# A change to a kernel

A Trainium2 kernel in Tile for eight cores. Each change is traced through the code before it is run; then its result is given, and at the end why.

## The inputs

From the reference program:

~~~python
D_MODEL = 1024
BATCH = 1
SEQ = 256
DEPTH = 1
HEAD_DIM = 64
N_NSA_HEADS = 8
N_NSA_KV = 2
NSA_REP = N_NSA_HEADS // N_NSA_KV
N_FOX_HEADS = 4
N_SB_HEADS = 4
D_NSA = N_NSA_HEADS * HEAD_DIM
D_FOX = N_FOX_HEADS * HEAD_DIM
D_SB = N_SB_HEADS * HEAD_DIM
D_MIX = D_NSA + D_FOX + D_SB
N_NSA_BRANCH = 3
CMP_LEN = 32
CMP_STRIDE = 16
CMP_HIDDEN = 128
SEL_LEN = 64
SEL_TOPK = 16
WINDOW = 512
Q_BLOCK = 128
N_EXPERTS = 32
TOP_K = 4
D_EXPERT = D_MODEL
SWIGLU_LIMIT = 7.0
SWIGLU_ALPHA = 1.702
MOE_BLOCK = 256
DEEPNORM_ALPHA = (2 * DEPTH) ** 0.25
DEEPNORM_BETA = (8 * DEPTH) ** -0.25
LN_EPS = 1e-5
RMS_EPS = 1e-6
NEG_INF = -1e30
FORGET_BIAS_INIT = 3.0
COL_NSA_Q = D_NSA
COL_NSA_KV = N_NSA_BRANCH * 2 * N_NSA_KV * HEAD_DIM
COL_NSA_GATE = N_NSA_BRANCH * N_NSA_HEADS
COL_FOX_QKV = 3 * D_FOX
COL_FOX_F = N_FOX_HEADS
COL_SB_QKV = 3 * D_SB
OFF_NSA_KV = COL_NSA_Q
OFF_NSA_GATE = OFF_NSA_KV + COL_NSA_KV
OFF_FOX_QKV = OFF_NSA_GATE + COL_NSA_GATE
F32 = jnp.float32
~~~

The reference program's inputs, by name, type and shape, before any split over the cores:

~~~text
x: bfloat16 [1, 256, 1024]
w_in: bfloat16 [1, 1024, 2844]
b_in: bfloat16 [1, 2844]
cmp_pos_k: bfloat16 [1, 32, 64]
cmp_pos_v: bfloat16 [1, 32, 64]
cmp_w1_k: bfloat16 [1, 2048, 128]
cmp_w2_k: bfloat16 [1, 128, 64]
cmp_w1_v: bfloat16 [1, 2048, 128]
cmp_w2_v: bfloat16 [1, 128, 64]
g_out: bfloat16 [1, 1024]
w_out: bfloat16 [1, 1024, 1024]
ln1_g: bfloat16 [1, 1024]
ln1_b: bfloat16 [1, 1024]
router_w: bfloat16 [1, 1024, 32]
router_b: bfloat16 [1, 32]
w_gate_up: bfloat16 [1, 32, 1024, 2048]
b_gate_up: bfloat16 [1, 32, 2048]
w_down: bfloat16 [1, 32, 1024, 1024]
b_down: bfloat16 [1, 32, 1024]
ln2_g: bfloat16 [1, 1024]
ln2_b: bfloat16 [1, 1024]
~~~

## The kernel

This version passes the check below. Parts that the changes do not touch are left out, as marked.

~~~python
import contextlib
import numpy as np
import concourse.tile as tile
from concourse import bass, mybir
F = mybir.dt.float32
H = mybir.dt.float16
B = mybir.dt.bfloat16
ALU = mybir.AluOpType
ACT = mybir.ActivationFunctionType
AX = mybir.AxisListType
GROUP = [list(range(8))]
ALPHA = 2.0 ** 0.25
NEG = -1e30
CAP = 128
def input_shard_spec():
    ax = ("core_a", "core_b", "hbm")
    return {
        "w_gate_up": (None, ax, None, None),
        "w_down": (None, ax, None, None),
        "b_gate_up": (None, ax, None),
        "cmp_w1_k": (None, ("core_b", "hbm"), None),
        "cmp_w1_v": (None, ("core_b", "hbm"), None),
        "cmp_pos_k": (None, ("core_b", "hbm"), None),
        "cmp_pos_v": (None, ("core_b", "hbm"), None),
    }
# ... lines 26 to 54 left out
def kernel(tc, ins, outs):
    nc = tc.nc
    V, A, G, T, S = nc.vector, nc.scalar, nc.gpsimd, nc.tensor, nc.sync
# ... lines 58 to 64 left out
    P = stack.enter_context(tc.sbuf_pool(name="const", bufs=1))
    WP = stack.enter_context(tc.sbuf_pool(name="wexp", bufs=3))
    att = contextlib.ExitStack()
    Q1 = att.enter_context(tc.sbuf_pool(name="att", bufs=1))
    xs = Q1.tile([128, 2, 1024], B, name="xs", tag="t4a")
# ... lines 70 to 75 left out
    NW = 13 * 64 + 28
    W = Q1.tile([128, 8, NW], B, name="W")
    (KC, VC, FQ, SQ, FK, SK, Q, KS, KW, VS, VW, FV, SV) = range(13)
    def offs(p):
        return {
            KC: 512 + (p // 4) * 64, VC: 640 + (p // 4) * 64, KS: 768 + (p // 4) * 64, VS: 896 + (p // 4) * 64,
            KW: 1024 + (p // 4) * 64, VW: 1152 + (p // 4) * 64, Q: p * 64,
            FQ: 1304 + (p // 2) * 64, FK: 1560 + (p // 2) * 64, FV: 1816 + (p // 2) * 64,
            SQ: 2076 + (p // 2) * 64, SK: 2332 + (p // 2) * 64, SV: 2588 + (p // 2) * 64,
        }
    os_ = offs(pid)
    def wload(blk):
        S.dma_start(out=W[:, :, blk * 64:blk * 64 + 64], in_=w_in[:, bass.ds(os_[blk], 64)].rearrange("(k p) c -> p k c", p=128))
    wload(KC)
    wload(VC)
    w1 = Q1.tile([128, 2, 4, 128], B, name="w1")
# ... lines 92 to 99 left out
    idx = P.tile([128, 128], F, name="idx")
    G.iota(idx[:], pattern=[[1, 128]], base=0, channel_multiplier=0, allow_small_or_imprecise_dtypes=True)
    pidx = P.tile([128, 1], F, name="pidx")
    G.iota(pidx[:], pattern=[[0, 1]], base=0, channel_multiplier=1, allow_small_or_imprecise_dtypes=True)
    identB = P.tile([128, 128], B, name="identB")
    V.tensor_scalar(out=identB[:], in0=idx[:], scalar1=pidx[:], scalar2=None, op0=ALU.is_equal)
    cft = P.tile([128, C_END], F, name="cft")
    G.dma_start(out=cft[:], in_=d_cf[bass.ds(pid_g, 1)].rearrange("a p c -> p (a c)"))
    brow = Q1.tile([1, NW], B, name="brow")
# ... lines 109 to 116 left out
    BO = {KC: 0, VC: 64, KS: 128, VS: 192, KW: 256, VW: 320, FQ: 384, FK: 448, FV: 512, SQ: 576, SK: 640, SV: 704, Q: 768}
    posr = Q1.tile([4, 2, 128], B, name="posr")
    for i, nm in enumerate(("k", "v")):
        G.dma_start(out=posr[:, i, :], in_=ins["cmp_pos_" + nm][0].rearrange("l d -> (l d)").rearrange("(l p) -> l p", p=128))
    w2 = Q1.tile([128, 2, 64], B, name="w2")
    for i, nm in enumerate(("k", "v")):
        G.dma_start(out=w2[:, i, :], in_=ins["cmp_w2_" + nm][0])
    natr = Q1.tile([128, 256], H, name="natr")
    G.iota(natr[:], pattern=[[16, 2], [32, 8], [1, 16]], base=0, channel_multiplier=0, allow_small_or_imprecise_dtypes=True)
    i32r = Q1.tile([128, 128], H, name="i32r")
    G.iota(i32r[:], pattern=[[0, 4], [1, 32]], base=0, channel_multiplier=0, allow_small_or_imprecise_dtypes=True)
    CM = cft[:, C_CM:C_CM + 32].rearrange("p (h n) -> p h n", h=2)
    ANYV, S01, S2 = cft[:, C_ANY:C_ANY + 2], cft[:, C_S01:C_S01 + 2], cft[:, C_S2:C_S2 + 2]
    OHG, OHF, G01 = cft[:, C_OHG:C_OHG + 8], cft[:, C_OHF:C_OHF + 4], cft[:, C_G01:C_G01 + 2]
    identH = P.tile([128, 128], H, name="identH")
    US = P.tile([128, 128], H, name="US")
    IOTA = P.tile([128, 128], H, name="IOTA")
    UT = Q1.tile([128, 2, 256], H, name="UT")
    NL = Q1.tile([128, 2, 256], H, name="NL")
    M = Q1.tile([128, 2, 256], B, name="M")
    MOWN = Q1.tile([128, 256], B, name="MOWN")
    SBM = Q1.tile([128, 256], B, name="SBM")
    BLKt = P.tile([128, 128], F, name="BLK")
    SEL = P.tile([128, 2, 32], H, name="SEL")
    kaug = {nm: Q1.tile([128, 256], H, name="ka_" + nm) for nm in ("ks", "kw")}
    ones = P.tile([128, 256], H, name="ones")
    G.memset(ones[:], 1.0)
    eps = P.tile([128, 2], F, name="eps")
    G.memset(eps[:, 0:1], 1e-6)
    G.memset(eps[:, 1:2], 1e-5)
    qa = Q1.tile([128, 256], H, name="qa")
    G.memset(qa[64:128, :], 1.0)
    fqa = Q1.tile([128, 128], H, name="fqa")
    fka = Q1.tile([128, 256], H, name="fka")
    sqa = Q1.tile([128, 128], H, name="sqa")
    ska = Q1.tile([128, 256], H, name="ska")
# ... lines 153 to 156 left out
    kcn = Q1.tile([64, 2, 288], H, name="kcn")
    G.memset(kcn[:, :, 256:288], 0.0)
    WA = Q1.tile([128, 1024], B, name="WA")
    WB = Q1.tile([64, 1024], B, name="WB")
# ... lines 161 to 164 left out
    rw = Q1.tile([128, 8, 32], B, name="rw")
    S.dma_start(out=rw[:], in_=ins["router_w"][0].rearrange("(k p) e -> p k e", p=128))
    gA = P.tile([128, 1], B, name="gA")
    gB = P.tile([64, 1], B, name="gB")
    go = ins["g_out"][0].unsqueeze(1)
    xo = Q1.tile([128, 256], B, name="xo")
    lnr = P.tile([4, 4, 256], B, name="lnr")
    rb = P.tile([32, 32], B, name="rb")
    bdn = Q1.tile([32, 1024], B, name="bdn")
    bgr = P.tile([64, 128], B, name="bgr")
    def pool_loads():
        G.dma_start(out=gA[0:64], in_=go[bass.ds(pid_g * 64, 64)])
        G.dma_start(out=gA[64:128], in_=go[bass.ds(512 + (pid_g // 2) * 64, 64)])
        G.dma_start(out=gB[:], in_=go[bass.ds(768 + (pid_g // 2) * 64, 64)])
        G.dma_start(out=bgr[:], in_=ins["b_gate_up"][0].rearrange("e (c p) -> (e c) p", p=128))
        for j in range(4):
            G.dma_start(out=xo[32 * j:32 * j + 32, :], in_=x[bass.ds(pid_g * 32, 32), 256 * j:256 * j + 256])
        for i, nm in enumerate(("ln1_g", "ln1_b", "ln2_g", "ln2_b")):
            G.dma_start(out=lnr[:, i, :], in_=ins[nm].rearrange("o (j c) -> (o j) c", j=4))
        G.dma_start(out=rb[:], in_=ins["router_b"][0:1, :].to_broadcast([32, 32]))
        G.dma_start(out=bdn[:], in_=ins["b_down"][0])
    wg, wd, last = [], [], []
    def chain(ins_):
        last.append(ins_)
        if len(last) > 4:
            tc.add_manual_dep(ins_.ins, last[-5].ins.name, mybir.DependencyInfo(mybir.DependencyClass.Sync, mybir.DependencyReason.DATA), reason="throttle")
    def load_wg(pool, e, **kw):
        t = pool.tile([128, 8, 2048], B, name="wg", **kw)
        for q in (0, 1024, 512, 1536):
            for k in range(0, 8, 2):
                chain(S.dma_start(out=t[:, k:k + 2, q:q + 512], in_=wgu_d[e, k * 128:(k + 2) * 128, q:q + 512].rearrange("(k p) c -> p k c", p=128)))
        wg.append(t)
    def load_wd(pool, e, **kw):
        t = pool.tile([128, 8, 1024], B, name="wd", **dict(dict(tag="wd"), **kw))
        for k in range(8):
            n, f = (k % 2, k - k % 2) if e == 3 else (k // 4, 2 * (k % 4))
            chain(S.dma_start(out=t[:, f:f + 2, n * 512:n * 512 + 512], in_=wdn_d[e, f * 128:(f + 2) * 128, n * 512:n * 512 + 512].rearrange("(f p) c -> p f c", p=128)))
        wd.append(t)
# ... lines 203 to 208 left out
    PS = psc.enter_context(tc.psum_pool(name="ps", bufs=8))
    def ps_(dt=F, n=512):
        return PS.tile([128, n], dt, name="ps", tag="ps")
    xT = Q1.tile([128, 8, 256], B, name="xT", tag="t4b")
    for h in range(2):
# ... lines 214 to 217 left out
        for q in range(2):
            src = pt[:].rearrange("p (k s h t) -> p k s h t", k=8, s=4, h=2)[:, :, :, q, :]
            dst = xT[:].rearrange("p k (h s t) -> p k h s t", h=2, s=8)[:, :, q, 4 * h:4 * h + 4, :]
            (V.tensor_copy if q == 0 else A.copy)(dst, src)
    pairs = [(KC, VC), (FQ, SQ), (FK, SK), (Q, KS), (KW, None)]
    pb = ps_()
# ... lines 224 to 227 left out
    bcol = P.tile([128, 5], F, name="bcol")
    V.tensor_copy(bcol[0:64, :], pb[0:64, 0:5])
    V.tensor_copy(bcol[64:128, 0:4], pb[64:128, 0:4])
    def project(j):
        pj = ps_()
        lo, n = pairs[j][0] * 64, 128 if pairs[j][1] is not None else 64
        for k in range(8):
            T.matmul(pj[0:n, 0:256], lhsT=W[:, k, lo:lo + n], rhs=xT[:, k, :], start=(k == 0), stop=(k == 7))
        return [(pj[64 * s:64 * s + 64, 0:256], bcol[64 * s:64 * s + 64, j:j + 1]) for s in range(2)]
    for i, (src, bc) in enumerate(project(0)):
        V.tensor_scalar(out=kcn[:, i, 0:256].rearrange("d (s h p) -> d h s p", h=2, p=16), in0=src.rearrange("d (h s p) -> d h s p", h=2, p=16),
                        scalar1=bc, scalar2=None, op0=ALU.add)
    posT = Q1.tile([128, 2, 4], B, name="posT")
# ... lines 241 to 244 left out
    kcx = Q1.tile([128, 2, 16, 4], H, name="kcx")
# ... lines 246 to 254 left out
    hidp = P.tile([128, 32], H, name="hidp")
    V.tensor_copy(hidp[:], php[:, 0:32])
    hida = P.tile([128, 8, 32], H, name="hida")
    with tc.collective(replica_groups=GROUP, shared_outs=[hida[:]], sems=1) as cc:
        cc.remote_dma_broadcast_einops(hida[:], hidp[:], remote_sem=cc.sems[0], repeat="R p f -> S p R f")
        cc.wait_inc(cc.sems[0], 16, acquire=[hida[:]])
    pool_loads()
    NATP = cft[:, C_NAT:C_NAT + 2]
    V.tensor_scalar(out=identH[:], in0=idx[:], scalar1=pidx[:], scalar2=None, op0=ALU.is_equal)
    for t in range(2):
        V.tensor_scalar(out=SBM[:, 128 * t:128 * t + 128], in0=natr[:, 0:128], scalar1=cft[:, C_SB + t:C_SB + t + 1], scalar2=NEG, op0=ALU.is_le, op1=ALU.mult)
# ... lines 266 to 268 left out
        V.tensor_scalar(out=t[0:64, :], in0=src[:, bass.ds(hq, 128)], scalar1=bc, scalar2=0.125, op0=ALU.add, op1=ALU.mult)
# ... lines 270 to 277 left out
    z1 = Q1.tile([128, 2, 128], F, name="z1", tag="z1")
    z2 = Q1.tile([128, 2, 128], F, name="z2")
    spt = Q1.tile([128, 2, 128], H, name="spt")
# ... lines 281 to 284 left out
        V.tensor_scalar(out=UT[:, t, :], in0=natr[:], scalar1=NATP[:, t:t + 1], scalar2=None, op0=ALU.is_ge)
        V.tensor_scalar(out=NL[:, t, :], in0=natr[:], scalar1=NATP[:, t:t + 1], scalar2=-1.0, op0=ALU.is_le, op1=ALU.mult)
    gn = Q1.tile([128, 2, 28], F, name="gn")
# ... lines 288 to 293 left out
    gsel = P.tile([128, 8], F, name="gsel")
    gtmp = P.tile([128, 2, 24], F, name="gtmp")
    ftm = P.tile([128, 2, 4], F, name="ftm")
    V.tensor_tensor(out=ftm[:], in0=gn[:, :, 24:28], in1=OHF.unsqueeze(1).to_broadcast([128, 2, 4]), op=ALU.mult)
    V.tensor_reduce(out=gsel[:, 6:8], in_=ftm[:], axis=AX.X, op=ALU.add)
    mx = P.tile([128, 8], F, name="mx")
    ls = P.tile([128, 8], F, name="ls")
    pr_ = Q1.tile([128, 5, 256], H, name="prob")
    (pq, bq), (pks, bks) = project(3)
    V.tensor_scalar(out=qa[0:64, :], in0=pq, scalar1=bq, scalar2=0.125, op0=ALU.add, op1=ALU.mult)
    A.activation(kaug["ks"][0:64, :], pks, ACT.Identity, bias=bks)
    lf = P.tile([128, 2, 4], F, name="lf")
# ... lines 306 to 308 left out
    V.scalar_tensor_tensor(out=spt[:], in0=zv, scalar=0.0, in1=z1[:], op0=ALU.max, op1=ALU.add)
# ... lines 310 to 312 left out
    aT = Q1.tile([128, 2, 128], H, name="aT")
    A.activation(aT[:], zv, ACT.Exp)
    V.scalar_tensor_tensor(out=lf[:, 1, 2:4], in0=gsel[:, 6:8], scalar=0.0, in1=lf[:, 1, 0:2], op0=ALU.min, op1=ALU.subtract)
    lfh = P.tile([128, 2, 2], H, name="lfh")
    V.tensor_copy(lfh[:, 0, :], lf[:, 1, 2:4])
    V.tensor_tensor(out=lfh[:, 1, :], in0=lf[:, 1, 2:4], in1=lfh[:, 0, :], op=ALU.subtract)
    V.tensor_scalar(out=MOWN[:], in0=natr[:], scalar1=cft[:, C_OWN:C_OWN + 1], scalar2=NEG, op0=ALU.is_gt, op1=ALU.mult)
    (pkw, bkw), _ = project(4)
    A.activation(kaug["kw"][0:64, :], pkw, ACT.Identity, bias=bkw)
    def scores(b, nm):
        sp = ps_()
        spv = sp[:].rearrange("p (h k) -> p h k", h=2)
        for h in range(2):
            T.matmul(spv[:, h, :], lhsT=qa[:, h * 128:h * 128 + 128], rhs=kaug[nm][:], start=True, stop=False)
            T.matmul(spv[:, h, :], lhsT=identB[:], rhs=M[:, h, :], start=False, stop=True)
        V.tensor_reduce(out=mx[:, 2 * b:2 * b + 2], in_=spv, axis=AX.X, op=ALU.max, negate=True)
        for h in range(2):
            i = 2 * b + h
            A.activation(pr_[:, i, :], spv[:, h, :], ACT.Exp, bias=mx[:, i:i + 1], accum_out=ls[:, i:i + 1])
# ... lines 332 to 337 left out
    crow = Q1.tile([1, 2, 256], H, name="crow")
    V.tensor_scalar(out=crow[:, 0, :], in0=pc[0:1, 0:256], scalar1=-1.0, scalar2=None, op0=ALU.mult)
    V.scalar_tensor_tensor(out=crow[:, 1, :], in0=pc[0:1, 0:256], scalar=-1.0, in1=crow[:, 0, :], op0=ALU.mult, op1=ALU.subtract)
    for h in range(2):
        V.tensor_scalar(out=M[:, h, :], in0=natr[:], scalar1=NATP[:, h:h + 1], scalar2=NEG, op0=ALU.is_gt, op1=ALU.mult)
    for nm in ("ks", "kw"):
        V.tensor_scalar(out=kaug[nm][64:65, :], in0=natr[64:65, :], scalar1=cft[64:65, C_SLOPE:C_SLOPE + 1], scalar2=None, op0=ALU.mult)
    scores(0, "ks")
    hid = P.tile([128, 2, 16], F, name="hid")
    hg = P.tile([128, 2, 32], F, name="hg")
    V.tensor_reduce(out=hg[:], in_=hida[:].rearrange("p (g r) n -> p g n r", g=2), axis=AX.X, op=ALU.add)
    hidf = hid[:].rearrange("p i n -> p (i n)")
    V.tensor_scalar(out=hidf, in0=hg[:, 0, :], scalar1=G01[:, 0:1], scalar2=None, op0=ALU.mult)
    V.scalar_tensor_tensor(out=hidf, in0=hg[:, 1, :], scalar=G01[:, 1:2], in1=hidf, op0=ALU.mult, op1=ALU.add)
    g1 = P.tile([128, 2, 16], F, name="g1")
    g2 = P.tile([128, 2, 16], F, name="g2")
    V.tensor_tensor(out=g1[:], in0=hid[:], in1=hid[:], op=ALU.mult)
    V.tensor_scalar(out=g1[:], in0=g1[:], scalar1=0.044715, scalar2=1.0, op0=ALU.mult, op1=ALU.add)
    V.tensor_tensor(out=g1[:], in0=g1[:], in1=hid[:], op=ALU.mult)
# ... lines 357 to 362 left out
    V.tensor_reduce(out=mx[:, 4:5], in_=sp[:, 0:256], axis=AX.X, op=ALU.max, negate=True)
    A.activation(pr_[:, 4, :], sp[:, 0:256], ACT.Exp, bias=mx[:, 4:5], accum_out=ls[:, 4:5])
    scores(1, "kw")
    vn = Q1.tile([128, 2, 256], H, name="vn")
# ... lines 367 to 373 left out
    V.tensor_scalar(out=g2[:], in0=g2[:], scalar1=1.0, scalar2=None, op0=ALU.add)
    V.reciprocal(g2[:], g2[:])
    gl = P.tile([128, 2, 16], H, name="gl")
    V.tensor_tensor(out=gl[:], in0=g2[:], in1=hid[:], op=ALU.mult)
    pk = ps_()
    T.matmul(pk[0:64, 0:16], lhsT=w2[:, 0, :], rhs=gl[:, 0, :], start=True, stop=True)
    kcmp = P.tile([64, 16], H, name="kcmp")
# ... lines 381 to 383 left out
    vcmp = P.tile([16, 64], H, name="vcmp")
    V.tensor_copy(vcmp[:], pv[0:16, 0:64])
    V.tensor_tensor(out=gtmp[:].rearrange("p h (b n) -> p (h b) n", b=3), in0=gn[:, :, 0:24].rearrange("p h (b n) -> p h b n", b=3),
                    in1=OHG.unsqueeze(1).to_broadcast([128, 6, 8]), op=ALU.mult)
    V.tensor_reduce(out=gsel[:, 0:6], in_=gtmp[:].rearrange("p h (b n) -> p (h b) n", b=3), axis=AX.X, op=ALU.add)
    gate = P.tile([128, 6], F, name="gate")
    A.activation(gate[:], gsel[:, 0:6], ACT.Exp, scale=-1.0)
    V.tensor_scalar(out=gate[:], in0=gate[:], scalar1=1.0, scalar2=None, op0=ALU.add)
    V.reciprocal(gate[:], gate[:])
    gv = gate[:].rearrange("p (h b) -> p h b", h=2)
    V.tensor_tensor(out=gv[:, :, 0:1], in0=gv[:, :, 0:1], in1=ANYV.unsqueeze(2), op=ALU.mult)
    sc = P.tile([128, 2, 16], F, name="sc")
    spc = ps_()
    for h in range(2):
        T.matmul(spc[:, h * 16:h * 16 + 16], lhsT=qa[0:64, h * 128:h * 128 + 128], rhs=kcmp[:], start=True, stop=True)
    V.tensor_tensor(out=sc[:], in0=spc[:, 0:32].rearrange("p (h n) -> p h n", h=2), in1=CM, op=ALU.add)
    mc = P.tile([128, 2], F, name="mc")
    V.tensor_reduce(out=mc[:], in_=sc[:], axis=AX.X, op=ALU.max, negate=True)
    pcm = P.tile([128, 2, 16], H, name="pcm")
    for h in range(2):
        A.activation(pcm[:, h, :], sc[:, h, :], ACT.Exp, bias=mc[:, h:h + 1], accum_out=ls[:, 5 + h:6 + h])
    coef = P.tile([128, 8], F, name="coef")
    V.reciprocal(coef[:, 0:7], ls[:, 0:7])
    for b, c0 in ((0, 5), (1, 0), (2, 2)):
        V.tensor_tensor(out=coef[:, c0:c0 + 2], in0=coef[:, c0:c0 + 2], in1=gv[:, :, b], op=ALU.mult)
    pT = Q1.tile([128, 5, 2, 128], H, name="pT")
    pvp = ps_()
    pvv = pvp[:, 0:448].rearrange("p (i d) -> p i d", d=64)
    for g_ in range(3):
        n = 2 if g_ < 2 else 1
        tp = ps_(H, 1024)
        tv = tp[:].rearrange("p (i t q) -> p i t q", i=4, t=2)
        for i in range(n):
            for kt in range(2):
                T.transpose(tv[:, i, kt, :], pr_[:, 2 * g_ + i, kt * 128:kt * 128 + 128], identH[:])
        (V.tensor_copy if g_ != 1 else A.copy)(pT[:, 2 * g_:2 * g_ + n], tv[:, 0:n])
    tp = ps_(H, 1024)
    pcT = Q1.tile([16, 2, 128], H, name="pcT")
    for h in range(2):
        T.transpose(tp[0:16, h * 128:h * 128 + 128], pcm[:, h, :], identH[:])
    V.tensor_copy(pcT[:], tp[0:16, 0:256].rearrange("p (h q) -> p h q", h=2))
    for i in range(5):
        vi = (0, 0, 1, 1, 2)[i]
        for kt in range(2):
            T.matmul(pvv[:, i, :], lhsT=pT[:, i, kt, :], rhs=vn[:, kt, vi * 64:vi * 64 + 64], start=(kt == 0), stop=(kt == 1), skip_group_check=True)
    for h in range(2):
        T.matmul(pvv[:, 5 + h, :], lhsT=pcT[:, h, :], rhs=vcmp[:], start=True, stop=True, skip_group_check=True)
    psb = ps_()
    for kt in range(2):
        T.matmul(psb[:, 0:64], lhsT=aT[:, kt, :], rhs=vn[:, kt, 192:256], start=(kt == 0), stop=(kt == 1))
    on = P.tile([128, 2, 64], F, name="on")
    onh = P.tile([128, 2, 64], H, name="onh")
    ofh = P.tile([128, 64], H, name="ofh")
    osh = P.tile([128, 64], H, name="osh")
    ss = P.tile([128, 4], F, name="ss")
    junk = Q1.tile([128, 4, 64], F, name="junk")
    for h in range(2):
        V.tensor_scalar(out=on[:, h, :], in0=pvv[:, h, :], scalar1=coef[:, h:h + 1], scalar2=None, op0=ALU.mult)
        V.scalar_tensor_tensor(out=on[:, h, :], in0=pvv[:, 2 + h, :], scalar=coef[:, 2 + h:3 + h], in1=on[:, h, :], op0=ALU.mult, op1=ALU.add)
        V.scalar_tensor_tensor(out=onh[:, h, :], in0=pvv[:, 5 + h, :], scalar=coef[:, 5 + h:6 + h], in1=on[:, h, :], op0=ALU.mult, op1=ALU.add)
        A.activation(junk[:, h, :], onh[:, h, :], ACT.Square, accum_out=ss[:, h:h + 1])
    V.tensor_scalar(out=ofh[:], in0=pvv[:, 4, :], scalar1=coef[:, 4:5], scalar2=None, op0=ALU.mult)
    V.tensor_copy(osh[:], psb[:, 0:64])
    A.activation(junk[:, 2, :], ofh[:], ACT.Square, accum_out=ss[:, 2:3])
    A.activation(junk[:, 3, :], osh[:], ACT.Square, accum_out=ss[:, 3:4])
    ssx = P.tile([128, 6], F, name="ssx")
    V.tensor_copy(ssx[:, 0:2], ss[:, 0:2])
    for f in range(2):
        V.tensor_scalar(out=ssx[:, 2 + 2 * f:4 + 2 * f], in0=S2, scalar1=ss[:, 2 + f:3 + f], scalar2=None, op0=ALU.mult)
    ssa = P.tile([128, 8, 6], F, name="ssa")
    rc = Q1.tile([128, 2, 1024], H, name="rc", tag="t4a")
    xa = P.tile([128, 2, 1024], H, name="xa")
    wm = P.tile([128, 2, 4], F, name="wm")
    col = contextlib.ExitStack()
    cc = col.enter_context(tc.collective(replica_groups=GROUP, shared_outs=[ssa[:], rc[:], xa[:], wm[:]], sems=4))
    if True:
        cc.remote_dma_broadcast_einops(ssa[:], ssx[:], remote_sem=cc.sems[0], repeat="R p f -> S p R f")
        oTA = Q1.tile([128, 256], H, name="oTA")
        oTB = Q1.tile([64, 128], H, name="oTB")
        pa, pbb = ps_(), ps_()
        for h in range(2):
            T.matmul(pa[0:64, h * 128:h * 128 + 128], lhsT=onh[:, h, :], rhs=identH[:], start=True, stop=True)
        T.matmul(pa[64:128, 0:128], lhsT=ofh[:], rhs=identH[:], start=True, stop=True)
        T.matmul(pbb[0:64, 0:128], lhsT=osh[:], rhs=identH[:], start=True, stop=True)
        V.tensor_scalar(out=oTA[0:64, :], in0=pa[0:64, 0:256], scalar1=gA[0:64], scalar2=None, op0=ALU.mult)
        V.tensor_scalar(out=oTA[64:128, 0:128], in0=pa[64:128, 0:128], scalar1=gA[64:128], scalar2=None, op0=ALU.mult)
        V.tensor_scalar(out=oTB[:], in0=pbb[0:64, 0:128], scalar1=gB[:], scalar2=None, op0=ALU.mult)
        po = {}
        for n in range(2):
            for h in range(2):
                po[h, n] = ps_()
                T.matmul(po[h, n][:], lhsT=oTA[0:64, h * 128:h * 128 + 128], rhs=WA[0:64, n * 512:n * 512 + 512], start=True, stop=True)
            po[2, n], po[3, n] = ps_(), ps_()
            T.matmul(po[2, n][:], lhsT=oTA[64:128, 0:128], rhs=WA[64:128, n * 512:n * 512 + 512], start=True, stop=True)
            T.matmul(po[3, n][:], lhsT=oTB[:], rhs=WB[:, n * 512:n * 512 + 512], start=True, stop=True)
        cc.wait_inc(cc.sems[0], 16, acquire=[ssa[:]])
    ssr = P.tile([128, 6], F, name="ssr")
    V.tensor_reduce(out=ssr[:], in_=ssa[:].rearrange("p r f -> p f r"), axis=AX.X, op=ALU.add)
    rr = P.tile([128, 6], F, name="rr")
    A.activation(ssr[:], ssr[:], ACT.Ln, scale=1.0 / 512.0, bias=eps[:, 0:1])
    A.activation(rr[:], ssr[:], ACT.Exp, scale=-0.5)
    rown = P.tile([128, 2], F, name="rown")
    rv = rr[:, 2:6].rearrange("p (a h) -> p a h", h=2)
    V.tensor_scalar(out=rown[:], in0=rv[:, :, 0], scalar1=S01[:, 0:1], scalar2=None, op0=ALU.mult)
    V.scalar_tensor_tensor(out=rown[:], in0=rv[:, :, 1], scalar=S01[:, 1:2], in1=rown[:], op0=ALU.mult, op1=ALU.add)
    mp = Q1.tile([128, 2, 1024], H, name="mp", tag="t4b")
    own = (pid_v % 2)
    for n in range(2):
        for h in range(2):
            A.activation(mp[:, h, n * 512:n * 512 + 512], po[h, n][:], ACT.Copy, scale=rr[:, h:h + 1])
    for n in range(2):
        mo = mp[:, bass.ds(own, 1), n * 512:n * 512 + 512].rearrange("p o c -> p (o c)")
        for i in range(2):
            V.scalar_tensor_tensor(out=mo, in0=po[2 + i, n][:], scalar=rown[:, i:i + 1], in1=mo, op0=ALU.mult, op1=ALU.add)
    if True:
        cc.remote_dma_broadcast_einops(rc[:], mp[:], remote_sem=cc.sems[1], rearrange="R (S p) h c -> S (R p) h c")
        V.tensor_scalar(out=US[:], in0=idx[:], scalar1=pidx[:], scalar2=None, op0=ALU.is_gt)
        G.tensor_copy(IOTA[:], idx[:])
        V.tensor_scalar(out=BLKt[:], in0=i32r[:], scalar1=cft[:, C_P32:C_P32 + 1], scalar2=1.0 / 1024.0, op0=ALU.is_equal, op1=ALU.mult)
        for h in range(2):
            V.tensor_scalar(out=SEL[:, h, :], in0=idx[:, 0:32], scalar1=cft[:, C_SEL + h:C_SEL + h + 1], scalar2=None, op0=ALU.is_equal)
        jrow = P.tile([4, 128], F, name="jrow")
        G.iota(jrow[:], pattern=[[1, 4], [0, 32]], base=0, channel_multiplier=-1, allow_small_or_imprecise_dtypes=True)
        lsel = P.tile([4, 128], B, name="lsel")
        V.tensor_scalar(out=lsel[:], in0=jrow[:], scalar1=0.0, scalar2=None, op0=ALU.is_equal)
        lnp = P.tile([128, 4, 256], B, name="lnp")
        for i in range(2):
            pln = ps_()
            T.matmul(pln[:], lhsT=lsel[:], rhs=lnr[:, 2 * i:2 * i + 2, :].rearrange("p a c -> p (a c)"), start=True, stop=True)
            A.copy(lnp[:, 2 * i:2 * i + 2, :], pln[:].rearrange("p (a c) -> p a c", a=2))
        tp = ps_(B, 1024)
        T.transpose(tp[:, 0:64], bgr[:], identB[0:64, 0:64])
        bgu = P.tile([128, 4, 16], F, name="bgu")
        V.tensor_copy(bgu[:], tp[:, 0:64].rearrange("p (e c) -> p e c", e=4))
        V.tensor_scalar(out=bgu[:, :, 8:16], in0=bgu[:, :, 8:16], scalar1=1.0, scalar2=None, op0=ALU.add)
        cc.wait_inc(cc.sems[1], 16, acquire=[rc[:]])
    def reduce_rows(rcv, ps):
        pr2 = ps()
        for j in range(4):
            for h in range(2):
                T.matmul(pr2[32 * j:32 * j + 32, 0:256], lhsT=SEL[:, h, :], rhs=rcv[:, h, 256 * j:256 * j + 256], start=(h == 0), stop=(h == 1))
        return pr2
    def layer_norm(tag, pool, ps, pr2, res, scale, gi, outs_):
        r = pool.tile([128, 256], F, name="r" + tag)
        st = P.tile([128, 8], F, name="st" + tag)
        jk = pool.tile([128, 256], F, name="jk" + tag)
        V.scalar_tensor_tensor(out=r[:], in0=res, scalar=scale, in1=pr2[:, 0:256], op0=ALU.mult, op1=ALU.add, accum_out=st[:, 0:1])
        V.scalar_tensor_tensor(out=jk[:], in0=r[:], scalar=1.0, in1=r[:], op0=ALU.mult, op1=ALU.mult, accum_out=st[:, 1:2])
        pst = ps()
        T.matmul(pst[:, 0:2], lhsT=BLKt[:], rhs=st[:, 0:2], start=True, stop=True)
        V.tensor_scalar(out=st[:, 4:5], in0=pst[:, 0:1], scalar1=pst[:, 0:1], scalar2=pst[:, 1:2], op0=ALU.mult, op1=ALU.subtract)
        A.activation(st[:, 5:6], st[:, 4:5], ACT.Ln, scale=-1.0, bias=eps[:, 1:2])
        A.activation(st[:, 6:7], st[:, 5:6], ACT.Exp, scale=-0.5)
        V.scalar_tensor_tensor(out=r[:], in0=r[:], scalar=pst[:, 0:1], in1=lnp[:, gi, :], op0=ALU.subtract, op1=ALU.mult)
        for o_ in outs_:
            V.scalar_tensor_tensor(out=o_, in0=r[:], scalar=st[:, 6:7], in1=lnp[:, gi + 1, :], op0=ALU.mult, op1=ALU.add)
    x1h = Q1.tile([128, 256], H, name="x1h")
    x1f = Q1.tile([128, 256], F, name="x1f", tag="z1")
    layer_norm("1", Q1, ps_, reduce_rows(rc, ps_), xo[:], ALPHA, 0, [x1h[:], x1f[:]])
    xinc = 0
    for j in range(4):
        xinc += cc.remote_dma_broadcast_einops(xa[:, :, 256 * j:256 * j + 256], x1h[32 * j:32 * j + 32, :], remote_sem=cc.sems[2], repeat="R (h p) c -> S (R p) h c", sizes={"h": 2, "p": 16})
    tp = ps_(H, 1024)
    for b in range(2):
        T.transpose(tp[:, b * 128:b * 128 + 128], x1h[:, b * 128:b * 128 + 128], identH[:])
    x1T = Q1.tile([128, 2, 128], H, name="x1T")
    V.tensor_copy(x1T[:], tp[:, 0:256].rearrange("p (b t) -> p b t", b=2))
    pl = ps_()
    i = 0
    for j in range(4):
        for b in range(2):
            T.matmul(pl[0:32, 0:32], lhsT=x1T[:, b, 32 * j:32 * j + 32], rhs=rw[:, 2 * j + b, :], start=(i == 0), stop=(i == 7))
            i += 1
    lg = P.tile([32, 32], F, name="lg")
    V.tensor_tensor(out=lg[:], in0=pl[0:32, 0:32], in1=rb[:], op=ALU.add)
    t8 = P.tile([32, 12], F, name="t8")
    V.max(out=t8[:, 0:8], in_=lg[:])
    V.tensor_scalar(out=t8[:, 8:9], in0=t8[:, 0:1], scalar1=-1.0, scalar2=None, op0=ALU.mult)
    ex = P.tile([32, 32], F, name="ex")
    exi = A.activation(ex[:], lg[:], ACT.Exp, bias=t8[:, 8:9])
    pre = A.preload_act_table_set("sigmoid_and_others")
    tc.add_manual_dep(pre.ins, exi.ins.name, mybir.DependencyInfo(mybir.DependencyClass.NoSync, mybir.DependencyReason.DATA), reason="order")
    wt = P.tile([32, 32], F, name="wt")
    V.scalar_tensor_tensor(out=wt[:], in0=lg[:], scalar=t8[:, 3:4], in1=ex[:], op0=ALU.is_ge, op1=ALU.mult, accum_out=t8[:, 9:10])
    V.reciprocal(t8[:, 10:11], t8[:, 9:10])
    V.tensor_scalar(out=wt[:], in0=wt[:], scalar1=t8[:, 10:11], scalar2=None, op0=ALU.mult)
    cc.remote_dma_broadcast_einops(wm[:], wt[:], remote_sem=cc.sems[3], rearrange="R (h p) (S e) -> S (R p) h e", sizes={"h": 2, "p": 16})
    cc.wait_inc(cc.sems[2], xinc, acquire=[xa[:]])
    cc.wait_inc(cc.sems[3], 16, acquire=[wm[:]])
    col.close()
    wth = P.tile([32, 32], H, name="wth")
    V.tensor_copy(wth[:], wt[:])
    tp = ps_(H, 1024)
    T.transpose(tp[0:32, 0:32], wth[:], identH[0:32, 0:32])
    wTt = P.tile([32, 32], H, name="wTt")
    V.tensor_copy(wTt[:], tp[0:32, 0:32])
    pbd = ps_()
    for j in range(4):
        T.matmul(pbd[32 * j:32 * j + 32, 0:256], lhsT=wTt[:], rhs=bdn[:, 256 * j:256 * j + 256], start=True, stop=True)
    res = P.tile([128, 256], F, name="res")
    V.scalar_tensor_tensor(out=res[:], in0=x1f[:], scalar=ALPHA, in1=pbd[:, 0:256], op0=ALU.mult, op1=ALU.add)
    att.close()
    psc.close()
    E1 = stack.enter_context(tc.sbuf_pool(name="e1", bufs=1, reuse_waits="tile"))
    EP = stack.enter_context(tc.sbuf_pool(name="ep", bufs=2, reuse_waits="tile"))
    PGU = stack.enter_context(tc.psum_pool(name="pgu", bufs=1, reuse_waits="tile"))
    PM = stack.enter_context(tc.psum_pool(name="pm", bufs=1, reuse_waits="tile"))
    load_wd(E1, 2)
    load_wg(WP, 3, tag="wg", bufs=3)
    load_wd(WP, 3, tag="wd", bufs=2)
    zer = E1.tile([128, 512], H, name="zer")
    V.memset(zer[:], 0.0)
    pgs = [PGU.tile([128, 512], F, name="pg%d" % i) for i in range(2)]
    pus = [PGU.tile([128, 512], F, name="pu%d" % i) for i in range(2)]
    pys = [PGU.tile([128, 512], F, name="py%d" % i) for i in range(2)]
    for z in pgs + pus:
        T.matmul(z[:], lhsT=zer[:, 0:128], rhs=zer[:], start=True, stop=True)
    mk = P.tile([128, 2, 4], H, name="mk")
    V.tensor_single_scalar(out=mk[:], in_=wm[:], scalar=0.0, op=ALU.is_gt)
    prk = PM.tile([128, 512], F, name="prk", tag="px", bufs=2)
    T.matmul(prk[:, 0:4], lhsT=US[:], rhs=mk[:, 0, :], start=True, stop=True)
    T.matmul(prk[:, 4:8], lhsT=US[:], rhs=mk[:, 1, :], start=True, stop=False)
    T.matmul(prk[:, 4:8], lhsT=ones[:, 0:128], rhs=mk[:, 0, :], start=False, stop=True)
    pct = PM.tile([128, 512], F, name="pct", tag="px", bufs=2)
    for h in range(2):
        T.matmul(pct[0:1, 0:4], lhsT=ones[:, 0:1], rhs=mk[:, h, :], start=(h == 0), stop=(h == 1))
    rk = P.tile([128, 2, 4], F, name="rk")
    V.tensor_scalar(out=rk[:], in0=mk[:], scalar1=-1000.0, scalar2=1000.0, op0=ALU.mult, op1=ALU.add)
    V.tensor_tensor(out=rk[:], in0=rk[:], in1=prk[:, 0:8].rearrange("p (h e) -> p h e", h=2), op=ALU.add)
    def set_shape(e):
        T.move_shape([T.shape_register(e)], [[(1, nvals[e])]])
    def dyn(eng, ap, i):
        return ap.shape_from_register(eng.shape_register(i))
    acts = [E1.tile([128, 8, CAP], B, name="act%d" % i) for i in range(2)]
    yTs = [E1.tile([128, 2, 4, CAP], H, name="yT%d" % i) for i in range(2)]
    yy = [E1.tile([128, 4, 512], H, name="yy%d" % n, tag="yy%d" % n) for n in range(2)]
    PwT = E1.tile([128, 4, 256], H, name="PwT")
    Pws = E1.tile([128, 4, 2, 128], H, name="Pws")
    xgs, Pms, pxs, ew, ptr = {}, {}, {}, {}, {}
    def one_hot(e):
        Pm = EP.tile([128, 2, CAP], B, name="Pm", bufs=4)
        for h in range(2):
            V.tensor_scalar(out=Pm[:, h, :], in0=IOTA[:], scalar1=rk[:, h, e:e + 1], scalar2=None, op0=ALU.is_equal)
        Pms[e] = Pm
    def gather(e):
        for c2 in range(2):
            px = PM.tile([128, 512], F, name="px", tag="px", bufs=2)
            for c in range(4):
                for h in range(2):
                    d0 = (4 * c2 + c) * 128
                    T.matmul(px[:, c * 128:c * 128 + 128], lhsT=xa[:, h, d0:d0 + 128], rhs=Pms[e][:, h, :], start=(h == 0), stop=(h == 1))
            pxs[e, c2] = px
        xgs[e] = EP.tile([128, 8, CAP], B, name="xg")
    def gathered(e, c2):
        (V.tensor_copy if c2 else A.copy)(xgs[e][:, 4 * c2:4 * c2 + 4, :], pxs[e, c2][:].rearrange("p (c s) -> p c s", c=4))
    def slot_weights(e):
        for h in range(2):
            G.tensor_scalar(out=Pws[:, e, h], in0=IOTA[:], scalar1=rk[:, h, e:e + 1], scalar2=wm[:, h, e:e + 1], op0=ALU.is_equal, op1=ALU.mult)
    def combine_weights():
        tp = PM.tile([128, 1024], H, name="tp", tag="px", bufs=2)
        for e in range(4):
            for h in range(2):
                T.transpose(tp[:, e * 256 + h * 128:e * 256 + h * 128 + 128], Pws[:, e, h, :], identH[:])
        A.copy(PwT[:], tp[:].rearrange("p (e t) -> p e t", e=4))
    def gate_up(e, f2):
        xg = xgs[e]
        if f2 == 0:
            ew[e] = [[EP.tile([128, 4, CAP], H, name=nm) for _ in range(2)] for nm in ("gt", "ut", "sg")]
        for u, pp in enumerate((pgs[f2], pus[f2])):
            for c in range(4):
                f0 = u * 1024 + (4 * f2 + c) * 128
                for k in range(8):
                    T.matmul(dyn(T, pp[:, c * 128:c * 128 + 128], e), lhsT=wg[e][:, k, f0:f0 + 128], rhs=dyn(T, xg[:, k, :], e), start=(k == 0), stop=(k == 7))
    def act_gate(e, f2):
        for c in range(4):
            f = 4 * f2 + c
            V.tensor_scalar(out=ew[e][0][f2][:, c, :], in0=pgs[f2][:, c * 128:c * 128 + 128], scalar1=bgu[:, e, f:f + 1], scalar2=7.0, op0=ALU.add, op1=ALU.min)
    def act_up(e, f2):
        gt, ut, sg = (ew[e][i][f2] for i in range(3))
        for c in range(4):
            f = 4 * f2 + c
            A.activation(ut[:, c, :], pus[f2][:, c * 128:c * 128 + 128], ACT.Identity, bias=bgu[:, e, 8 + f:9 + f])
        A.activation(sg[:], gt[:], ACT.Sigmoid, scale=1.702)
    def act_mul(e, f2):
        gt, ut, sg = (ew[e][i][f2] for i in range(3))
        V.tensor_scalar(out=ut[:], in0=ut[:], scalar1=8.0, scalar2=-6.0, op0=ALU.min, op1=ALU.max)
        V.tensor_tensor(out=sg[:], in0=gt[:], in1=sg[:], op=ALU.mult)
        V.tensor_tensor(out=acts[e % 2][:, 4 * f2:4 * f2 + 4, :], in0=sg[:], in1=ut[:], op=ALU.mult)
    def down(e):
        for n in range(2):
            for c in range(4):
                d0 = (4 * n + c) * 128
                for f in range(8):
                    T.matmul(dyn(T, pys[n][:, c * 128:c * 128 + 128], e), lhsT=wd[e][:, f, d0:d0 + 128], rhs=dyn(T, acts[e % 2][:, f, :], e), start=(f == 0), stop=(f == 7))
    def down_copy(e, n):
        (A.copy if n else V.tensor_copy)(yTs[e % 2][:, n], pys[n][:].rearrange("p (c s) -> p c s", c=4))
    def to_slots(e, n):
        ptr[e, n] = PM.tile([128, 512], H, name="ptr", tag="px", bufs=2)
        for c in range(4):
            T.transpose(ptr[e, n][:, c * 128:c * 128 + 128], yTs[e % 2][:, n, c, :], identH[:])
    def slots_copy(e, n):
        (A.copy if n else V.tensor_copy)(yy[n][:, e, :], ptr[e, n][:])
    acc_o = [pgs[0], pus[0], pgs[1], pus[1]]
    def combine(e, n, h, **kw):
        T.matmul(acc[2 * n + h][:], lhsT=PwT[:, e, h * 128:h * 128 + 128], rhs=yy[n][:, e, :], skip_group_check=True, **kw)
    op = E1.tile([128, 2, 1024], H, name="op", tag="s1")
    ext = E1.tile([128, 2, 1024], B, name="ext")
    def warm(n, bank):
        for _ in range(n):
            T.matmul(bank[:], lhsT=zer[:, 0:128], rhs=zer[:], start=True, stop=True)
    ET = mybir.EngineType
    def overflow():
        with tc.If(more_v[0], preferred_fallthrough_block=False):
            wgF = WP.tile([128, 8, 2048], B, name="wg", tag="wg", bufs=3)
            wdF = E1.tile([128, 8, 1024], B, name="wd", tag="wd")
            rk2 = EP.tile([128, 2, 4], F, name="rk2", bufs=1)
            V.tensor_scalar(out=rk2[:], in0=rk[:], scalar1=-float(CAP), scalar2=None, op0=ALU.add)
            (gt_, pw_), (ut_, pt_), (sg_, yf_) = ([EP.tile([128, 4, CAP], H, name=nm) for _ in range(2)] for nm in ("gt", "ut", "sg"))
            gt, ut, sg = gt_[:, 0, :], ut_[:, 0, :], sg_[:, 0, :]
            ptf, yff = pt_[:, 0:2, :].rearrange("p a s -> p (a s)"), yf_[:].rearrange("p a s -> p (a s)")
            Pm = EP.tile([128, 2, CAP], B, name="Pm", bufs=4)
            xg = EP.tile([128, 8, CAP], B, name="xg")
            ac = acts[0]
            bgc = EP.tile([128, 1, 16], F, name="bgc", bufs=1)
            for z in acc_o:
                T.matmul(z[:], lhsT=zer[:, 0:128], rhs=zer[:], start=True, stop=False, skip_group_check=True)
            with tc.For_i(0, 4) as e:
                for k in range(8):
                    S.dma_start(out=wgF[:, k, :], in_=wgu_d[bass.ds(e, 1), k * 128:(k + 1) * 128].rearrange("o p c -> (o p) c"))
                    S.dma_start(out=wdF[:, k, :], in_=wdn_d[bass.ds(e, 1), k * 128:(k + 1) * 128].rearrange("o p c -> (o p) c"))
                for h in range(2):
                    V.tensor_scalar(out=Pm[:, h, :], in0=IOTA[:], scalar1=rk2[:, h, bass.ds(e, 1)], scalar2=None, op0=ALU.is_equal)
                    V.tensor_scalar(out=pw_[:, h, :], in0=IOTA[:], scalar1=rk2[:, h, bass.ds(e, 1)], scalar2=wm[:, h, bass.ds(e, 1)], op0=ALU.is_equal, op1=ALU.mult)
                V.tensor_copy(bgc[:], bgu[:, bass.ds(e, 1), :])
                tp = PM.tile([128, 1024], H, name="tp", tag="px", bufs=2)
                for h in range(2):
                    T.transpose(tp[:, h * 128:h * 128 + 128], pw_[:, h, :], identH[:])
                V.tensor_copy(ptf, tp[:, 0:256])
                for c in range(8):
                    px = PM.tile([128, 512], F, name="px", tag="px", bufs=2)
                    for h in range(2):
                        T.matmul(px[:, 0:128], lhsT=xa[:, h, c * 128:c * 128 + 128], rhs=Pm[:, h, :], start=(h == 0), stop=(h == 1))
                    V.tensor_copy(xg[:, c, :], px[:, 0:128])
                for f in range(8):
                    for u in range(2):
                        for k in range(8):
                            f0 = u * 1024 + f * 128
                            T.matmul(pys[u][:, 0:128], lhsT=wgF[:, k, f0:f0 + 128], rhs=xg[:, k, :], start=(k == 0), stop=(k == 7))
                    V.tensor_scalar(out=gt, in0=pys[0][:, 0:128], scalar1=bgc[:, 0, f:f + 1], scalar2=7.0, op0=ALU.add, op1=ALU.min)
                    V.tensor_scalar(out=ut, in0=pys[1][:, 0:128], scalar1=bgc[:, 0, 8 + f:9 + f], scalar2=8.0, op0=ALU.add, op1=ALU.min)
                    V.tensor_scalar(out=ut, in0=ut, scalar1=-6.0, scalar2=None, op0=ALU.max)
                    A.activation(sg, gt, ACT.Sigmoid, scale=1.702)
                    V.tensor_tensor(out=sg, in0=gt, in1=sg, op=ALU.mult)
                    V.tensor_tensor(out=ac[:, f, :], in0=sg, in1=ut, op=ALU.mult)
                for n in range(2):
                    for f in range(8):
                        T.matmul(pys[n][:], lhsT=ac[:, f, :], rhs=wdF[:, f, n * 512:n * 512 + 512], start=(f == 0), stop=(f == 7))
                    V.tensor_copy(yff, pys[n][:])
                    for h in range(2):
                        T.matmul(acc_o[2 * n + h][:], lhsT=ptf[:, h * 128:h * 128 + 128], rhs=yff, start=False, stop=False, skip_group_check=True)
            for z in acc_o:
                T.matmul(z[:], lhsT=zer[:, 0:128], rhs=zer[:], start=False, stop=True, skip_group_check=True)
            for n in range(2):
                for h in range(2):
                    V.tensor_copy(ext[:, h, n * 512:n * 512 + 512], acc_o[2 * n + h][:])
    with tc.manual_schedule(engines={ET.PE, ET.DVE, ET.Activation, ET.Pool}):
        one_hot(0)
        cnt = P.tile([1, 5], mybir.dt.int32, name="cnt")
        V.tensor_scalar(out=cnt[:, 0:4], in0=pct[0:1, 0:4], scalar1=1.0, scalar2=float(CAP), op0=ALU.max, op1=ALU.min)
        cx = P.tile([1, 4], F, name="cx")
        V.tensor_reduce(out=cx[:, 0:1], in_=pct[0:1, 0:4], axis=AX.X, op=ALU.max)
        more = P.tile([1, 1], mybir.dt.int32, name="more")
        V.tensor_single_scalar(out=more[:], in_=cx[:, 0:1], scalar=float(CAP), op=ALU.is_gt)
        V.tensor_scalar(out=cx[:, 1:2], in0=cx[:, 0:1], scalar1=float(CAP), scalar2=511.0, op0=ALU.is_gt, op1=ALU.mult)
        V.tensor_scalar(out=cnt[:, 4:5], in0=cx[:, 1:2], scalar1=1.0, scalar2=None, op0=ALU.add)
        one_hot(1)
        for e in range(4):
            slot_weights(e)
        G.memset(ext[:], 0.0)
        for z in pys:
            warm(1, z)
        gather(0)
        warm(2, pgs[0])
        _, nvals = nc.values_load_multi_w_load_instructions(cnt[0:1, 0:5], engines=[mybir.EngineType.PE], min_val=1, max_val=512, skip_runtime_bounds_check_because="clamped above")
        set_shape(0)
        for c2 in range(2):
            gathered(0, c2)
        one_hot(2)
        one_hot(3)
        def expert(e):
            gate_up(e, 0)
            if e < 3:
                gather(e + 1)
                set_shape(e + 1)
            gate_up(e, 1)
            act_gate(e, 0)
            act_up(e, 0)
            if e < 3:
                gathered(e + 1, 0)
                gathered(e + 1, 1)
            act_gate(e, 1)
            act_up(e, 1)
        expert(0)
        T.move_shape([T.shape_register(4)], [[(1, nvals[4])]])
        _, more_v = nc.values_load_multi_w_load_instructions(more[0:1, 0:1], engines=[ET.PE, ET.DVE, ET.Activation, ET.Pool, ET.SP], min_val=0, max_val=1, skip_runtime_bounds_check_because="result of a comparison")
        act_mul(0, 0)
        combine_weights()
        act_mul(0, 1)
        expert(1)
        act_mul(1, 0)
        down(0)
        down_copy(0, 0)
        act_mul(1, 1)
        down_copy(0, 1)
        gate_up(2, 0)
        gather(3)
        set_shape(3)
        act_gate(2, 0)
        act_up(2, 0)
        gathered(3, 0)
        gathered(3, 1)
        gate_up(2, 1)
        for n in range(2):
            to_slots(0, n)
        down(1)
        act_gate(2, 1)
        act_up(2, 1)
        act_mul(2, 0)
        act_mul(2, 1)
        for n in range(2):
            slots_copy(0, n)
        for n in range(2):
            down_copy(1, n)
        warm(5, pgs[0])
        down(2)
        for n in range(2):
            to_slots(1, n)
            slots_copy(1, n)
        for n in range(2):
            down_copy(2, n)
        warm(3, pgs[0])
        for n in range(2):
            to_slots(2, n)
            slots_copy(2, n)
    overflow()
    rc2 = WP.tile([128, 2, 1024], H, name="rc2", tag="wg", bufs=3)
    fbuf = WP.tile([128, 4096], B, name="fbuf", tag="wd", bufs=2)
    fin = fbuf[:, 0:2048].rearrange("p (r c) -> p r c", r=8)
    bg3 = fbuf[:, 2048:4096]
    G.memset(bg3, 0.0)
    G.memset(bg3[0:2, 1024:2048], 1.0)
    G.dma_start(out=bg3[0:1, :], in_=ins["b_gate_up"][0][3:4, :])
    cc = stack.enter_context(tc.collective(replica_groups=GROUP, shared_outs=[rc2[:], fin], sems=6))
    with tc.manual_schedule(engines={ET.PE, ET.DVE, ET.Activation, ET.Pool}):
        acc = [PM.tile([128, 512], F, name="acc", tag="px", bufs=2) for _ in range(2)] + pys
        def gate_up_last(f2):
            for u, pp in enumerate((pgs[f2], pus[f2])):
                for c in range(4):
                    r = (8 * u + 4 * f2 + c) * 128
                    T.matmul(pp[:, c * 128:c * 128 + 128], lhsT=bg3[:, r:r + 128], rhs=ones[:, 0:128], start=True, stop=False)
                    for k in range(8):
                        f0 = u * 1024 + (4 * f2 + c) * 128
                        T.matmul(dyn(T, pp[:, c * 128:c * 128 + 128], 3), lhsT=wg[3][:, k, f0:f0 + 128], rhs=dyn(T, xgs[3][:, k, :], 3), start=False, stop=(k == 7))
        def combine_first(n):
            for h in range(2):
                for e in range(3):
                    combine(e, n, h, start=(e == 0), stop=False)
                T.matmul(dyn(T, acc[2 * n + h][:], 4), lhsT=identB[:], rhs=dyn(T, ext[:, h, n * 512:n * 512 + 512], 4), start=False, stop=False, skip_group_check=True)
        combine_first(0)
        combine_first(1)
        gate_up_last(0)
        gate_up_last(1)
        def down_last(n, f0):
            for f in range(f0, f0 + 2):
                T.matmul((pgs, pus)[n][0][:], lhsT=acts[1][:, f, :], rhs=wd[3][:, f, 512 * n:512 * n + 512], start=(f == 0), stop=(f == 7), skip_group_check=True)
        for f2 in range(2):
            gt, ut, sg = (EP.tile([128, 512], H, name=nm) for nm in ("gt", "ut", "sg"))
            V.tensor_scalar(out=gt[:], in0=pgs[f2][:], scalar1=7.0, scalar2=None, op0=ALU.min)
            A.activation(sg[:], gt[:], ACT.Sigmoid, scale=1.702)
            for b in range(2):
                V.tensor_scalar(out=ut[:, 256 * b:256 * b + 256], in0=pus[f2][:, 256 * b:256 * b + 256], scalar1=8.0, scalar2=-6.0, op0=ALU.min, op1=ALU.max)
            V.tensor_tensor(out=sg[:], in0=gt[:], in1=sg[:], op=ALU.mult)
            V.tensor_tensor(out=acts[1][:, 4 * f2:4 * f2 + 4, :].rearrange("p c s -> p (c s)"), in0=sg[:], in1=ut[:], op=ALU.mult)
            for f in (4 * f2, 4 * f2 + 2):
                for n in range(2):
                    down_last(n, f)
        A.preload_act_table_set("natural_log_exp_and_others")
        for n in range(2):
            (A.copy if n else V.tensor_copy)(yy[n][:, 3, :], (pgs, pus)[n][0][:])
        for n in range(2):
            for h in range(2):
                combine(3, n, h, start=False, stop=True)
            for h in range(2):
                (A.copy if h else V.tensor_copy)(op[:, h, n * 512:n * 512 + 512], acc[2 * n + h][:])
            cc.remote_dma_broadcast_einops(rc2[:, :, n * 512:n * 512 + 512], op[:, :, n * 512:n * 512 + 512], remote_sem=cc.sems[n], rearrange="R (S p) h c -> S (R p) h c")
        warm(2, pgs[1])
    free = [pgs[0], pus[0]]
    def ps():
        free.reverse()
        return free[0]
    for n in range(2):
        cc.wait_inc(cc.sems[n], 16, acquire=[rc2[:, :, n * 512:n * 512 + 512]])
    ob = E1.tile([128, 256], B, name="ob")
    layer_norm("2", E1, ps, reduce_rows(rc2, ps), res[:], 1.0, 2, [ob[:]])
    ov = out[0].rearrange("(r t) (j c) -> j t r c", t=32, c=256)
    for j in range(4):
        cc.remote_dma_broadcast_einops(fin[32 * j:32 * j + 32], ob[32 * j:32 * j + 32, :], remote_sem=cc.sems[2 + j], repeat="R p c -> S p R c")
    for j in range(4):
        cc.wait_inc(cc.sems[2 + j], 16, acquire=[fin[32 * j:32 * j + 32]])
        (S, A)[j % 2].dma_start(out=ov[j], in_=fin[32 * j:32 * j + 32])
    stack.close()
~~~

## The check

Each version is built for the chip and then run in the instruction-level simulator with its race detector on. The run must end, and the outputs must be finite and agree with the reference within bounds. A version can fail by a data race, a semaphore race, a deadlock, NaN or inf, wrong values, a read of memory that it has not written, or a refusal by the build. The simulator fills memory that was never written with NaN and refuses most reads of bytes that still belong to an earlier tile. Tile gives a tile its slot at its first write; tiles of one tag take their slots in the order in which the code first writes them, while other ready work may be reordered; a deadlock over slots is found when the kernel is built. The race detector takes semaphore waits and drains, with what follows from them, as order. Queue order serves between TensorE's matmuls and transposes, except in the row-tile case below; on another engine it does not order a compute instruction's write after an earlier compute instruction's read, whatever the distance. It also counts as data races, when nothing orders them, two engines on one PSUM bank and 32-partition quadrant, reads included; two matmuls from different row tiles of one tiling mode into one bank and quadrant; and two Pool instructions in which different Q7 cores both read or both write the same 16 partitions, the cores being counted from each operand's start partition. A wait on an engine's compute instruction covers its earlier compute instructions. Most reads of SBUF or PSUM bytes last written under another tensor's name are refused, padding included.

## Change 1, to the kernel above

~~~diff
--- before.py
+++ after.py
@@ -795,6 +795,8 @@
         down_copy(0, 0)
         act_mul(1, 1)
         down_copy(0, 1)
+    overflow()
+    with tc.manual_schedule(engines={ET.PE, ET.DVE, ET.Activation, ET.Pool}):
         gate_up(2, 0)
         gather(3)
         set_shape(3)
@@ -825,7 +827,6 @@
         for n in range(2):
             to_slots(2, n)
             slots_copy(2, n)
-    overflow()
     rc2 = WP.tile([128, 2, 1024], H, name="rc2", tag="wg", bufs=3)
     fbuf = WP.tile([128, 4096], B, name="fbuf", tag="wd", bufs=2)
     fin = fbuf[:, 0:2048].rearrange("p (r c) -> p r c", r=8)
~~~

### Trace

1. Hunk 1 (after `down_copy(0, 1)`) closes the manual block, calls `overflow()`, and opens a second manual block on the same four engines before `gate_up(2, 0)`. It touches what is in `overflow()`, among it WP tag "wg" (`wgF`), E1 tag "wd" (`wdF`), EP tags rk2/gt/ut/sg/Pm/xg/bgc, PM tag "px", `acts[0]`, `pgs`, `pus`, `pys`, `ext` and `more_v`. Hunk 2 removes the old call after `slots_copy(2, n)`, so `rc2` and `fbuf` now follow the second manual block directly.

2. Is `more_v` loaded before its `tc.If`? `values_load_multi_w_load_instructions(more...)` stands after `expert(0)`, with PE, DVE, Activation, Pool and SP. The call now comes after `expert(1)` and `down(0)`, so the value exists on all five engines.

3. PSUM contents across the new place. At the call, `pgs`/`pus` hold expert 1's sums, already read by `act_gate(1, ·)` and `act_up(1, ·)`. `gate_up(2, 0)` starts anew with `start=(k == 0)`. `pys` holds expert 0's down product, read by `down_copy(0, 0)` and `down_copy(0, 1)`; `down(1)` starts anew. Nothing live is overwritten.

4. Does `ac = acts[0]` destroy something needed? `acts[0]` held expert 0, read by `down(0)` before the call. `act_mul(2, ·)` refills it before `down(2)`. `acts[1]` (expert 1, for `down(1)`) is not written by `overflow()`. `yTs[0]` waits for `to_slots(0, n)`, also untouched. `ext` is cleared by `G.memset(ext[:], 0.0)` early, written by the branch, and read only in `combine_first`. These values survive.

5. EP slots. `Pm` bufs=4: tiles 0..3 are written, and the branch's fifth takes `Pms[0]`, last read in `gather(0)`. `Pms[3]` stays live for `gather(3)`, in another slot. `xg` bufs=2: tiles 0, 1, 2 are written, the third by `gathered(2, ·)` in `expert(1)`. The branch's tile needs the slot of `xgs[1]`, last read by `gate_up(1, 1)`, so it is free. `xgs[3]` then follows the branch's tile while `xgs[2]` stays live. `gt`/`ut`/`sg`: two slots each, and `ew[1]` is finished with at `act_mul(1, 1)`. No cycle here.

6. WP tag "wg", bufs=3. `wg[3]` is the printed `load_wg(WP, 3, tag="wg", bufs=3)`; the loads of 0 to 2 are left out. If they share the tag, `wg[3]` takes the slot of `wg[0]`, and `wgF` the slot of `wg[1]`, released after `gate_up(1, 1)`. `wg[2]` and `wg[3]` hold the other two. That fits, and `rc2` comes later.

7. E1 tag "wd". `load_wd(E1, 2)` passes no keyword, so `dict(dict(tag="wd"), **kw)` gives tag "wd" in E1, whose pool has `bufs=1`. `wdF = E1.tile([128, 8, 1024], B, name="wd", tag="wd")` therefore needs the one slot that `wd[2]` occupies. `wd[2]` is written first, being loaded before the manual blocks. Who reads `wd[2]` last? `down(2)`: `lhsT=wd[e][:, f, d0:d0 + 128]` with e=2.

8. Old order: `down(2)` ran before `overflow()`, so the slot was released before the first `S.dma_start(out=wdF[:, k, :], ...)`. New order: at the call only `down(0)` has been issued. `down(1)` and `down(2)` stand in the second manual block. The first write of `wdF` (loop trip e=0, k=0) must wait for the release of `wd[2]`, which depends on the `down(2)` matmuls.

9. Could `down(2)` be moved ahead of the branch? It is on PE, an engine under manual schedule, behind `gate_up(2, 0)` and `down(1)` in that block. The `tc.If` body is scheduled as a discrete unit and contains PE matmuls, among them `acc_o[...]` and `rhs=wdF[:, f, ...]`. Data forbids it as well: `down(2)` reads `acts[0]` written by `act_mul(2, ·)`, which must follow the branch's writes and reads of `ac`; likewise `gate_up(2, 0)` overwrites `pgs[0]` and `pus[0]`, which the branch reads into `ext`. Thus `wdF` waits for `down(2)`, and `down(2)` waits for the branch containing `wdF`: a closed cycle.

10. Does it matter that the branch may not be taken at run time? Slots are assigned when the kernel is built, with the branch's instructions included, so the cycle exists whatever `more_v` is. No second E1 "wd" slot is printed.

11. Weighing: values, banks, `wg` and EP slots close. The single-slot E1 "wd" tag does not, and it is met on every schedule, during slot assignment and before any simulated access. The forecast is a slot deadlock found at build, between the first write of `wdF` and the last reads of `wd[2]` in `down(2)`.

Verdict before the run: it deadlocks (chance of passing: 3 in 100).

### Result

The version deadlocked.

~~~text
concourse.bass_interp.DeadlockException: Deadlock detected!
Tile fbuf_2041 (needed by I-2042, InstMemset from kernel.py::834) is waiting for a slot of tag 'wd' of pool 'wexp' (bufs=2); all of that tag's slots are held by wd_246, wd_822.
Tile wd_1388 (needed by I-1386, BassTileConditionalBlock from kernel.py::696) is waiting for a slot of tag 'wd' (without tag= or offset=, a tile's tag is its name) of pool 'e1' (bufs=1); all of that tag's slots are held by wd_796.
If the tiles on a line above must be live at the same time, raise bufs= for their tag or give some of them another tag.
Core 0, ins I-1687, InstMatmult from kernel.py::656 deadlocked waiting for instruction I-1675, InstTensorCopy from kernel.py::748 to complete in instruction I-1687
Core 0, ins I-1688, InstMatmult from kernel.py::656 deadlocked waiting for instruction I-1675, InstTensorCopy from kernel.py::748 to complete in instruction I-1688
Core 0, ins I-1688, InstMatmult from kernel.py::656 deadlocked waiting for instruction I-1687, InstMatmult from kernel.py::656 to start in instruction I-1688
Core 0, ins I-1689, InstMatmult from kernel.py::656 deadlocked waiting for instruction I-1688, InstMatmult from kernel.py::656 to start in instruction I-1689
Core 0, ins I-1692, InstMatmult from kernel.py::656 deadlocked waiting for instruction I-1675, Ins
~~~

## Trying a fix

Steps 7 to 9 found it: wd_1388 is `wdF`, wd_796 is `wd[2]`, I-1386 the `tc.If`, with `e1` tag 'wd' at bufs=1. The moved `overflow()` call closes the cycle. The blocked `fbuf_2041` follows from it. Reusing `wgF` needs no second 16 KiB slot.

~~~diff
--- before.py
+++ after.py
@@ -696,5 +696,4 @@
         with tc.If(more_v[0], preferred_fallthrough_block=False):
             wgF = WP.tile([128, 8, 2048], B, name="wg", tag="wg", bufs=3)
-            wdF = E1.tile([128, 8, 1024], B, name="wd", tag="wd")
             rk2 = EP.tile([128, 2, 4], F, name="rk2", bufs=1)
             V.tensor_scalar(out=rk2[:], in0=rk[:], scalar1=-float(CAP), scalar2=None, op0=ALU.add)
@@ -711,5 +710,4 @@
                 for k in range(8):
                     S.dma_start(out=wgF[:, k, :], in_=wgu_d[bass.ds(e, 1), k * 128:(k + 1) * 128].rearrange("o p c -> (o p) c"))
-                    S.dma_start(out=wdF[:, k, :], in_=wdn_d[bass.ds(e, 1), k * 128:(k + 1) * 128].rearrange("o p c -> (o p) c"))
                 for h in range(2):
                     V.tensor_scalar(out=Pm[:, h, :], in0=IOTA[:], scalar1=rk2[:, h, bass.ds(e, 1)], scalar2=None, op0=ALU.is_equal)
@@ -736,7 +734,9 @@
                     V.tensor_tensor(out=sg, in0=gt, in1=sg, op=ALU.mult)
                     V.tensor_tensor(out=ac[:, f, :], in0=sg, in1=ut, op=ALU.mult)
+                for k in range(8):
+                    S.dma_start(out=wgF[:, k, 0:1024], in_=wdn_d[bass.ds(e, 1), k * 128:(k + 1) * 128].rearrange("o p c -> (o p) c"))
                 for n in range(2):
                     for f in range(8):
-                        T.matmul(pys[n][:], lhsT=ac[:, f, :], rhs=wdF[:, f, n * 512:n * 512 + 512], start=(f == 0), stop=(f == 7))
+                        T.matmul(pys[n][:], lhsT=ac[:, f, :], rhs=wgF[:, f, n * 512:n * 512 + 512], start=(f == 0), stop=(f == 7))
                     V.tensor_copy(yff, pys[n][:])
                     for h in range(2):
~~~

The branch no longer asks for an `e1` 'wd' slot, so `down(2)` can release `wd[2]` later and `fbuf` can follow `down(1)`. No space is added. The down weights overwrite `wgF[:, k, 0:1024]` only after the gate matmuls have read it, a dependency Tile tracks within one tile. `wgF` likely gets the slot of `wg[1]`, already free. The remaining risk is a second fault hidden behind the deadlock, such as stale PSUM columns, which look finite. Chance of passing: 85 in 100.

The patched version passed the check.

The pass confirms that `wdF`'s claim on the single `e1` slot closed the cycle and that `fbuf_2041` was only a consequence. The patch cures the fault for the check and keeps the early `overflow()`; it was not run on a chip. It gives up the branch's overlap of down-weight loads with the gate and up matmuls. The forecast's link from `fbuf` to `down(1)` rests on left-out loads. No output shows whether the branch was taken.

## Why change 1 failed

The deciding rule, from the stated check and the message, is that a tile whose tag has no free slot waits until the uses of a holder are done, and that a deadlock over slots is found at build, with the branch counted. Before the change, `overflow()` stood after `slots_copy(2, n)`, so `down(2)` was already issued and `wd[2]` could give its slot back.

On a chip. The build stops while the instructions are being ordered, so no program exists and nothing reaches a chip.

The trace in hindsight. The forecast of a deadlock was right, and steps 7 to 9 decided it. Step 10 holds too: the branch counts at build. Steps 3 to 6 were not tested by the failed build. The pass of the patched version shows that the slots they discuss raise no further deadlock, though which slot `wgF` takes still rests on left-out loads. The trace did not foresee the message's line on `fbuf` in 'wexp'; the patched version left that tag alone and passed, so the line was a consequence.

To carry over. When a block that is scheduled as a unit and allocates a tile is moved earlier, find the tile that must give up its slot and check that its last use can still come before the block, even if the block is a branch that may never be taken.
